# A change to a kernel

A Trainium2 kernel in raw Bass. Each change is traced through the code before it is run; then its result is given, and at the end why.

## The inputs

From the reference program:

~~~python
D_MODEL = 1024
BATCH = 1
SEQ = 512
DEPTH = 1
CTX_LEN = 256
GRID_W = 64
MIX_WIDTH = 2 * D_MODEL
SSD_DINNER = MIX_WIDTH // 2
SSD_HEADDIM = 64
SSD_HEADS = SSD_DINNER // SSD_HEADDIM
SSD_GROUPS = 2
SSD_STATE = 64
SSD_CHUNK = 128
SSD_CONV_CH = SSD_DINNER + 2 * SSD_GROUPS * SSD_STATE
GDN_WIDTH = MIX_WIDTH - SSD_DINNER
GDN_HEADDIM = 128
GDN_HEADS = GDN_WIDTH // GDN_HEADDIM
GDN_CHUNK = 64
GDN_CONV_CH = 3 * GDN_WIDTH
CONV_K = 5
N_DIR = 2
D_FF = 4 * D_MODEL
EPS = 1e-6
IN_SIZES = (SSD_DINNER, SSD_CONV_CH, N_DIR * SSD_HEADS, GDN_CONV_CH, GDN_WIDTH, N_DIR * GDN_HEADS, N_DIR * GDN_HEADS)
IN_DIM = sum(IN_SIZES)
_first_inputs = first_inputs
_narrow_inputs = first_inputs
DEPTH_2 = 2
MLA_HEADS = 8
QK_NOPE_DIM = 64
QK_ROPE_DIM = 32
V_HEAD_DIM = 64
Q_LORA_RANK = 384
KV_LORA_RANK = 256
ROPE_THETA = 10000.0
Q_BLOCK = 128
MLA_WIDTH = MLA_HEADS * V_HEAD_DIM
POOL_WINDOWS = (2, 4, 8, 16)
POOL_GROUP_DIM = 64
SG_HEADS = 4
SG_HEAD_DIM = 64
SG_CHUNK = 128
def setup_inputs(seed=0):
    out = dict(first_inputs(seed))
    for name, value in second_inputs(seed + 1).items():
        if name != "x":
            out[name + "_2"] = value
    return out
def setup_inputs(seed=0):
    import zlib
    import numpy as np
    out = dict(_drawn_inputs(seed))
    spreads = {}
    factors = {'ssd_D': 8.0,
     'mix_norm_2': 8.0,
     'q_norm_2': 8.0,
     'kv_norm_2': 8.0,
     'w_uq_2': 6.133,
     'pool_scale_2': 8.0,
     'sg_norm_2': 8.0,
     'b_s_2': 8.0,
     'ffn_norm_2': 7.516}
    for name, (base, spread) in spreads.items():
        noise = np.random.default_rng([zlib.crc32(name.encode()), seed]).standard_normal(out[name].shape)
        drawn = base * np.exp(spread * noise) if base else spread * noise
        out[name] = __import__('jax').numpy.asarray(drawn.astype(out[name].dtype))
    for name, factor in factors.items():
        out[name] = (out[name] * factor).astype(out[name].dtype)
    return out
~~~

## The kernel

This version passes the check below. Parts that the changes do not touch are left out, as marked.

~~~python
import numpy as np
from contextlib import ExitStack
import concourse.bass as bass
from concourse import mybir
F32, F32R, BF16, I32 = mybir.dt.float32, mybir.dt.float32r, mybir.dt.bfloat16, mybir.dt.int32
ACT = mybir.ActivationFunctionType
ALU = mybir.AluOpType
AX = mybir.AxisListType
P = 128
D = 1024
KB = D // P
CTX, LAT = 256, 512
# ... lines 13 to 24 left out
MH, MN = 8, 64
NEG = -1e30
CONVW = 2 + CTX + 2 + (LAT // ROW) * (ROW + 2)
def jobs():
# ... lines 29 to 31 left out
    for l in range(2):
        out += [(f"win{l}", 8, 12, 1), (f"uk{l}", 8, 1, 1), (f"uv{l}", 8, 1, 1), (f"uq{l}", 6, 4, 1),
# ... lines 34 to 38 left out
JOBS = jobs()
# ... lines 40 to 42 left out
        self.u0 = sum(j[2] for j in JOBS[:i])
        self.b0 = sum(j[2] // j[3] for j in JOBS[:i] if not j[0].startswith("uv"))
        self.next_kc = JOBS[i + 1][1] if i + 1 < len(JOBS) else None
JOB = {j[0]: Job(i) for i, j in enumerate(JOBS)}
# ... lines 47 to 78 left out
def layout(x, c, ctx, c_ctx, w_mod, b_mod, norm1_g, w_in, ssd_conv_w, ssd_conv_b, ssd_dt_bias, ssd_A_log,
# ... lines 80 to 107 left out
    for l in range(2):
# ... lines 109 to 112 left out
        cols = np.concatenate([np.concatenate([96 * h + 64 + r(16), 96 * h + 80 + r(16), 96 * h + 80 + r(16),
                                               96 * h + 64 + r(16), 96 * h + r(64)]) for h in range(MH)])
        def joined(w, n):
            return np.ascontiguousarray(w.reshape(-1, n, P, w.shape[2]).transpose(0, 2, 1, 3).reshape(-1, P, n * w.shape[2]))
        stream[f"uq{l}"] = joined(units(np.asarray(w_uq_2)[l], cols), 2)
        wk = np.asarray(w_ukv_2)[l]
        stream[f"uk{l}"] = joined(units(wk, np.concatenate([128 * h + r(64) for h in range(MH)])), 4)
        stream[f"uv{l}"] = joined(wk[:, np.concatenate([128 * h + 64 + r(64) for h in range(MH)])].reshape(2, P, 512), 2)
# ... lines 121 to 164 left out
        if self.per is not None and name in self.per:
# ... lines 166 to 182 left out
def build_kernel(nc, a, out):
    ctx = ExitStack()
    with ctx:
        base = 16512
        tensors = {}
        def at(name, kb, shape, dt=F32):
            tensors[name] = nc.alloc_sbuf_tensor_at(name, [shape[0], int(np.prod(shape[1:]))], dt, offset=base + int(kb * 1024))
            return tensors[name]
# ... lines 191 to 194 left out
        bank = [ctx.enter_context(nc.psum_tensor(f"bank{i}", [P, 512], F32)) for i in range(8)]
        raw = [at(f"raw{s}", 4 * s, (P, 1024)) for s in range(2)]
        whi = [at(f"whi{s}", 8 + 4 * s, (P, 1024), F32R) for s in range(2)]
        wlo = [at(f"wlo{s}", 16 + 4 * s, (P, 1024), F32R) for s in range(2)]
# ... lines 199 to 261 left out
        hi_ready, lo_ready, unit_done, out_taken = (sem(n) for n in ("hi_ready", "lo_ready", "unit_done", "out_taken"))
# ... lines 263 to 294 left out
        def pe_products(pe, need, u, k, out, rhi, rlo, kc, cols, start=True, stop=True, each=None):
            pe.wait_ge(hi_ready, u + 1)
            pe.wait_ge(lo_ready, u + 1)
            for s in range(kc):
                if each is not None:
                    need(each)
                w_hi, w_lo = whi[k][:, s * P:(s + 1) * P], wlo[k][:, s * P:(s + 1) * P]
# ... lines 302 to 304 left out
            mm.then_inc(unit_done, 1)
        def split_hi(act, u, k, kc):
            act.wait_ge(raw_loaded[k], 16 * (u // 2 + 1) if isinstance(u, int) else u * 8 + (16 - 8 * k))
            if not isinstance(u, int) or u >= 2:
                act.wait_ge(unit_done, u - 1)
            act.activation(whi[k][:, 0:kc * P], raw[k][:, 0:kc * P], ACT.Identity).then_inc(hi_ready, 1)
        def split_lo(dve, u, k, kc):
            dve.wait_ge(hi_ready, u + 1)
            if not isinstance(u, int) or u >= 2:
                dve.wait_ge(unit_done, u - 1)
            dve.tensor_tensor(wlo[k][:, 0:kc * P], raw[k][:, 0:kc * P], whi[k][:, 0:kc * P].bitcast(F32),
# ... lines 316 to 341 left out
        C, DB0, S, KD, PM, DT0, DT1, VN, QE, QKD, VB = ([at(f"{n}{q}", kb + 2 * q, (P, 512)) for q in range(4)] for n, kb in (
            ("C", 0), ("DB", 8), ("S", 36), ("KD", 52), ("PM", 140), ("DU", 148), ("DT1", 156), ("VN", 164), ("QE", 172),
            ("QKD", 180), ("VB", 188)))
# ... lines 345 to 406 left out
            return src.rearrange("p d c h -> p c d h"), gparts[:, a].rearrange("p (c d h) -> p c d h", c=c[1] - c[0], d=2)
        def rowcol(i, n=1):
            return ex(rowsel[:, i:i + 1], P)
        def ex(ap, n):
            return ap.broadcast_to((P, n))
        def b4(ap, n=4):
            return ap.unsqueeze(1).broadcast_to((P, n, ap.shape[1]))
        def h4(t, n=4):
            return t.rearrange("p (h t) -> p h t", h=n)
        def scal4(ap, w):
            return ap.unsqueeze(2).broadcast_to((P, ap.shape[1], w))
        rsy = [at(f"rsy{g}", 203.125 + 2 * g, (P, LAT)) for g in range(2)]
        ynb = [at(f"ynb{s}", kb, (P, 4 * LAT)) for s, kb in enumerate((44, 52))]
        yshi, yslo = at("yshi", 60, (P, KB * LAT), F32R), at("yslo", 140, (P, KB * LAT), F32R)
        yghi, yglo = at("yghi", 124, (P, KB * LAT), F32R), at("yglo", 164, (P, KB * LAT), F32R)
        gate = at("gate", 100, (P, KB * LAT))
        sqo, tmo, rso = ([at(f"{n}{s}", kb + 2 * s, (P, LAT)) for s in range(2)] for n, kb in (("sqo", 36), ("tmo", 40), ("rso", 52)))
        xr = at("xr", 180, (P, KB * LAT))
        bhi, blo = at("bhi", 36, (P, KB * LAT), F32R), at("blo", 52, (P, KB * LAT), F32R)
        ahi, alo = at("ahi", 68, (P, KB * LAT), F32R), at("alo", 84, (P, KB * LAT), F32R)
        sqr = [at(f"sqr{s}", 100 + 2 * s, (P, LAT)) for s in range(2)]
        rsx, rskv = at("rsx", 104, (P, LAT)), at("rskv", 106, (P, LAT))
        tt = [at(f"tt{s}", 108 + 2 * s, (P, LAT)) for s in range(2)]
        rt = [at(f"rt{s}", 112 + 2 * s, (P, LAT)) for s in range(2)]
        pf = at("pf", 116, (P, 12 * LAT))
        vts = at("vts", 116, (P, 8 * P))
        chi, clo = at("chi", 140, (P, 5 * LAT), F32R), at("clo", 150, (P, 5 * LAT), F32R)
        vh = at("vh", 160, (P, 4 * LAT))
        lnq = at("lnq", 160, (P, LAT))
        rv = [at(f"rv{s}", 164 + 2 * s, (P, LAT)) for s in range(2)]
        eb = [at(f"eb{s}", 168 + 2 * s, (P, LAT)) for s in range(3)]
        rb0, accy, ropeq = at("rb0", 168, (P, LAT)), at("accy", 170, (P, LAT)), at("ropeq", 172, (P, LAT))
        pt = [at(f"pt{s}", 174 + 2 * s, (P, LAT)) for s in range(2)]
        rq = at("rq", 174, (P, LAT))
        wsb = at("wsb", 178, (P, 4 * P))
        rope = at("rope", 196, (P, LAT))
        cntb = at("cntb", 198, (P, 2 * LAT))
        bsb = at("bsb", 202, (P, 2 * P))
        wpb = at("wpb", 203, (P, P))
        smal = at("smal", 203.5, (P, 9))
        rkt, lnt = at("rkt", 203.625, (P, 4)), at("lnt", 203.6875, (P, 4))
        lnb = at("lnb", 203.75, (P, LAT))
        accx = at("accx", 205.75, (P, LAT))
        fm = at("fm", 35.25, (P, 8))
        qh, kh = at("qh", 68, (P, MH * LAT)), at("kh", 84, (P, MH * LAT))
        px = [at(f"px{s}", kb, (P, 528)) for s, kb in enumerate((36, 38.0625, 40.125, 52, 54.0625))]
        accq, acckv = at("accq", 56.25, (P, LAT)), at("acckv", 60, (P, LAT))
        vsq = [at(f"vsq{s}", 62 + 2 * s, (P, LAT)) for s in range(2)]
        posb = at("posb", 140, (64, LAT), I32)
        ra, rb = (at(n, k, (64, LAT)) for n, k in (("ra", 142), ("rb", 144)))
        block_names = ("q_ready", "q_used", "t_ready", "t_hi", "t_lo", "back_loaded", "xr_loaded", "v_ready", "tab_loaded",
                  "rope_step", "rope_sin", "a_hi", "xsq_ready", "sq_added", "gln", "grs_ready",
                  "rb_ready", "c_hi",
                  "vt_copied", "u_gelu", "qk_ln",
                  "qk_rs", "uv_taken", "kr_copied",
                  "fin_pool", "out_stored")
        (q_ready, q_used, t_ready, t_hi, t_lo, back_loaded, xr_loaded, v_ready, tab_loaded,
         rope_step, rope_sin, a_hi, xsq_ready, sq_added, gln, grs_ready,
         rb_ready, c_hi,
         vt_copied, u_gelu, qk_ln,
         qk_rs, uv_taken, kr_copied,
         fin_pool, out_stored) = (sem(n) for n in block_names)
        s2_full, mx_ready, e_ready, pn_ready, tp_full, pt_ready, pv_done, pd_ready, pw_full, relu_ready, f_hi, f_lo, silu_ready, v_sq, v_sum_full, v_ln, v_rs, gv_ready, vt_full, ws_full, mix_t, mix_lo, qk_sum_full, uk_full, uq_full, kr_ready, ray_ready, tm_ready, fin_dve, gsum_full, c_lo, a_lo, taken, v_gelu, mix_hi, ra_ready = (
            gram_full, at_ready, dec_ready, kd_ready, gb_full, nv_ready, dr_full, zeroed, e5_full, pm_ready, cum_taken, gp_ready, row_parts, qsq_ready, qsum_full, ksq_ready, rk_ready, s_ready, ks_full, o_full, o_added, r_ready, s_full, ktm_full, egb_full, qe_ready, d64_ready, dt64_ready, dt_ready, p5_full, inv_done[0], inv_done[1], inv_done[2], y_taken, l_ready, sc_copied)
        s2_full_0, mx_ready_0, e_ready_0, pn_ready_0, tp_full_0, pt_ready_0, pv_done_0, pd_ready_0, pw_full_0, relu_ready_0, f_hi_0, f_lo_0, silu_ready_0, v_sq_0, v_sum_full_0, v_ln_0, v_rs_0, gv_ready_0, vt_full_0, ws_full_0, mix_t_0, mix_lo_0, qk_sum_full_0, uk_full_0, uq_full_0, kr_ready_0, ray_ready_0, tm_ready_0, fin_dve_0, gsum_full_0, c_lo_0, a_lo_0, taken_0, v_gelu_0, mix_hi_0, ra_ready_0 = (
            12, 24, 24, 20, 24, 24, 24, 8, 24, 48, 3, 2, 11, 8, 8, 8, 3, 20, 20, 16, 16, 20, 20, 20, 16, 16, 24, 24, 24, 24, 65, 65, 65, 8, 32, 4)
        def blk(t, b, n=1):
# ... lines 474 to 479 stand in the diff
        def ffn_jobs(l):
            return [(JOB[f"gu{l}{j}"], JOB[f"dn{l}{j}"]) for j in range(3)]
        width = [kc for _, kc, n, _ in JOBS for _ in range(n)]
        def next_width(u):
            return width[u + 2] if u + 2 < len(width) else None
        outs = [("wout", 8)] + [(f"{n}{j}", 8) for j in range(4) for n in ("up", "down")]
        for l in range(2):
            outs += [(f"win{l}", 12), (f"uk{l}", 4), (f"uq{l}", 8), (f"wo{l}", 8)]
            for j in range(3):
                outs += [(f"gu{l}{j}", JOB[f"gu{l}{j}"].n), (f"dn{l}{j}", 8)]
        first_out, _o = {}, 0
        for n, k in outs:
            first_out[n] = _o
            _o += k
        GROUP = {"wout": 0, "down3": 1, "wo0": 2, "dn02": 3, "wo1": 4, "dn12": 5}
        ring = {}
        for gr in range(6):
            for b in range(1, KB):
                for w in ("x", "y") if gr == 1 else ("x",):
                    ring[w, gr, b] = len(ring)
            if gr in (1, 3):
                for i in (1, 2, 4):
                    ring["c", gr // 2, i] = len(ring)
        def f_up(j, b):
            return 8 * j + b
        def f_gu(l, j, i):
            return 32 + 22 * l + 8 * j + i
# ... lines 507 to 509 left out
        def _(sp_):
# ... lines 511 to 520 left out
            def stream(job):
# ... lines 522 to 529 left out
                if True:
                    for j in range(job.n):
# ... lines 532 to 535 left out
                        for m in late_mods(j):
                            if m == 16:
                                sp_.wait_ge(lo_out, 2 * KB)
                            elif m >= 20:
# ... lines 540 to 545 left out
            stream(JOB["qkvx"])
            def zg_load(b):
                u = JOB["zg"].u0 + b
# ... lines 549 to 596 left out
            tail = [(job, j) for job in (JOB[j[0]] for j in JOBS[2:]) for j in range(job.n)]
# ... lines 598 to 624 left out
            def load_scores(t, q):
                if t > NCTX:
                    sp_.wait_ge(o_full, 4 * (t - NCTX - 1) + q + 1)
                elif q == 0:
# ... lines 629 to 639 left out
            after_zg = JOB["wout"].u0
# ... lines 641 to 646 left out
            sp_.wait_ge(unit_done, after_zg)
# ... lines 648 to 710 left out
        def _(pe):
# ... lines 712 to 734 left out
            job = JOB["qkvx"]
# ... lines 736 to 765 left out
            def block_products(u, s):
# ... lines 767 to 771 left out
                w_hi, w_lo = whi[k][:, s * P:(s + 1) * P], wlo[k][:, s * P:(s + 1) * P]
# ... lines 773 to 778 left out
            for s in range(KB):
                pe.wait_ge(lo_out, 2 * (s + 1))
                for u in range(2):
                    mm = block_products(u, s)
                    if s == KB - 1:
                        mm.then_inc(unit_done, 1)
            for u in range(2, job.n):
# ... lines 786 to 788 left out
                mm.then_inc(unit_done, 1)
# ... lines 790 to 850 left out
            def zg_half(b, half):
                u, k = JOB["zg"].u0 + b, b % 2
# ... lines 853 to 859 left out
                for s in range(4 * half, 4 * half + 4):
                    w_hi, w_lo = whi[k][:, s * P:(s + 1) * P], wlo[k][:, s * P:(s + 1) * P]
# ... lines 862 to 864 left out
                if half == 1:
                    mm.then_inc(unit_done, 1)
# ... lines 867 to 995 left out
            def key_rows(t, q):
                if t:
                    pe.wait_ge(s_ready, 4 * (t - 1) + q + 1)
                elif q < 2:
# ... lines 1000 to 1088 left out
            def passes(out, w_hi, w_lo, x_hi, x_lo, start, stop):
                pe.matmul(out, w_hi, x_hi, start=start, stop=False)
                pe.matmul(out, w_hi, x_lo, start=False, stop=False)
                return pe.matmul(out, w_lo, x_hi, start=False, stop=stop)
            def unit(u, o, hi, lo, order, ready=None, start=True, stop=True):
                k, dst = u % 2, bank[o % 2][:, :]
                pe.wait_ge(lo_ready, u + 1)
                if start and o >= 2:
                    pe.wait_ge(taken, taken_0 + o - 1)
                for n, s in enumerate(order):
# ... lines 1099 to 1101 left out
                    mm = passes(dst, whi[k][:, c], wlo[k][:, c], blk(hi, s), blk(lo, s), start and n == 0,
                                stop and n == len(order) - 1)
                mm.then_inc(unit_done, 1)
# ... lines 1105 to 1116 left out
            job = JOB["wout"]
            for k, (b, e) in enumerate(WOUT):
# ... lines 1119 to 1124 left out
                for s in range(KB):
                    if k == 0:
                        pe.wait_ge(t_lo, s + 1)
                    elif k == 6:
# ... lines 1129 to 1131 left out
                    mm = passes(dst, whi[u % 2][:, c], wlo[u % 2][:, c], blk(hi, s), blk(lo, s), e == 0 and s == 0,
                                e == 1 and s == KB - 1)
                mm.then_inc(unit_done, 1)
# ... lines 1135 to 1139 left out
            for j, (up, down) in enumerate(mlp_jobs()):
                for b in range(KB):
                    unit(up.u0 + b, first_out[up.name] + b, ahi, alo, blocks, (lambda s: (a_lo, a_lo_0 + s + 1)) if j + b == 0 else None)
                for b in range(KB):
                    unit(down.u0 + b, first_out[down.name] + b, bhi, blo, blocks, (lambda s: (f_lo, f_lo_0 + f_up(j, s) + 1)) if b == 0 else None)
            for l in range(2):
                g = 1 + 2 * l
                job, o = JOB[f"win{l}"], first_out[f"win{l}"]
                for i in range(12):
                    unit(job.u0 + i, o + i, ahi, alo, blocks, (lambda s: (a_lo, a_lo_0 + 8 * g + s + 1)) if i == 0 else None)
                    if i == 0:
                        if l == 0:
                            group_sum(g, accy, bank[6])
                        group_sum(g, accx, bank[7]).then_inc(gsum_full, 1)
                    elif i == 6:
# ... lines 1155 to 1161 left out
                    elif i == 7:
# ... lines 1163 to 1166 left out
                    elif i == 10:
# ... lines 1168 to 1172 left out
                                                  const("ident"))
                            mm.then_inc(vt_full, 1)
                u, o = JOB[f"uk{l}"].u0, first_out[f"uk{l}"]
                pe.wait_ge(lo_ready, u + 1)
                pe.wait_ge(c_lo, c_lo_0 + 5 * l + 5)
                for b in range(4):
                    pe.wait_ge(taken, taken_0 + o + b - 1)
                    for s in range(2):
                        c = slice((2 * b + s) * P, (2 * b + s + 1) * P)
                        mm = passes(bank[(o + b) % 2][:, :], whi[u % 2][:, c], wlo[u % 2][:, c], blk(chi, 3 + s), blk(clo, 3 + s), s == 0, s == 1)
                    mm.then_inc(unit_done if b == 3 else uk_full, 1)
                pe.wait_ge(vt_copied, 2 * l + 2)
                pe.wait_ge(tab_loaded, 32 + 48 * (l + 1))
                for b in range(2):
                    for e in range(2):
                        for c in range(4):
                            x = 2 * b + e
                            mm = pe.matmul(bank[2 + b][64 * e:64 * e + 64, c * P:(c + 1) * P],
                                           vts[:, (4 * b + c) * P + 64 * e:(4 * b + c) * P + 64 * e + 64], wsb[:, x * P:(x + 1) * P],
                                           start=True, stop=True)
                    mm.then_inc(ws_full, 1)
                u = JOB[f"uv{l}"].u0
                pe.wait_ge(lo_ready, u + 1)
                for t in range(4):
                    for s in range(2):
                        x = slice((3 + s) * LAT + t * P, (3 + s) * LAT + (t + 1) * P)
                        c = slice(s * LAT, (s + 1) * LAT)
                        pe.matmul(bank[4 + t][:, :], chi[:, x], whi[u % 2][:, c], start=(s == 0), stop=False)
# ... lines 1201 to 1233 stand in the diff
                        for e in range(2):
                            h = 2 * hp + e
                            mm = pe.matmul(bank[4 + hp % 2][64 * e:64 * e + 64, qb * P:(qb + 1) * P],
                                           vh[:, kb_ * LAT + h * 64:kb_ * LAT + (h + 1) * 64], pt[e][:, kb_ * P:(kb_ + 1) * P],
                                           start=(kb_ == 0), stop=(kb_ == 3))
                            if kb_ == 3:
# ... lines 1240 to 1245 stand in the diff
                        r = slice(64 * e, 64 * e + 64)
                        mm = pe.matmul(bank[7][r, :], wpb[r, b * 64:(b + 1) * 64], px[b][r, 0:LAT], start=True, stop=True)
                    mm.then_inc(pw_full, 1)
                scores(0)
                scores(1)
                for m in range(n_att):
                    if m + 2 < n_att:
                        scores(m + 2)
                    pe.wait_ge(pn_ready, pn_ready_0 + m0 + m + 1)
                    if m == 0:
                        pe.wait_ge(mix_lo, mix_lo_0 + 8 * l + 2)
                        pe.wait_ge(uv_taken, l + 1)
                    elif m >= 2:
                        pe.wait_ge(pt_ready, pt_ready_0 + m0 + m - 1)
                    for kb_ in range(4):
                        mm = pe.transpose(bank[(3, 6)[m % 2]][:, kb_ * P:(kb_ + 1) * P], eb[m % 3][:, kb_ * P:(kb_ + 1) * P], const("ident"))
                    mm.then_inc(tp_full, 1)
                    if m >= 2 and m % 2 == 0:
# ... lines 1264 to 1269 stand in the diff
                for b in range(KB):
                    unit(job.u0 + b, o + b, bhi, blo, tuple(place), (lambda s: (mix_lo, mix_lo_0 + 8 * l + place[s])) if b == 0 else None)
                g = 2 + 2 * l
                for j, (gu, dn) in enumerate(ffn_jobs(l)):
                    for b in range(gu.n):
                        unit(gu.u0 + b, first_out[gu.name] + b, ahi, alo, blocks, (lambda s: (a_lo, a_lo_0 + 8 * g + s + 1)) if j + b == 0 else None)
                        if j + b == 0:
                            group_sum(g, accx, bank[7]).then_inc(gsum_full, 1)
                    for b in range(KB):
                        unit(dn.u0 + b, first_out[dn.name] + b, bhi, blo, range(dn.kc),
                             (lambda s: (f_lo, f_lo_0 + f_gu(l, j, s) + 1)) if b == 0 else None)
            group_sum(5, accx, bank[7]).then_inc(gsum_full, 1)
        @block.scalar
        def _(act):
            need = Need(act)
            act.wait_ge(c_loaded, 16)
            for v in range(2):
                act.activation(c_rows[:, v * D:(v + 1) * D], c_rows[:, v * D:(v + 1) * D], ACT.Silu).then_inc(c_ready, 1)
            need(const_loaded, 32)
            need(x_loaded, 16)
            for b in range(KB):
                if b >= 2:
                    act.wait_ge(sq_used, b - 1)
                act.activation(sq[b % 2][:, :], v3(xt, KB)[:, b, :], ACT.Square).then_inc(sq_ready, 1)
            act.wait_ge(sq_used, KB)
            for bk, lo, hi in ((bank[5], 0, CTX), (bank[4], CTX, TOK)):
                act.activation(root[:, lo:hi], bk[:, 0:hi - lo], ACT.Ln, bias=EPS, scale=1.0 / D).then_inc(root_ready, 1)
            act.wait_ge(root_ready, 2)
            act.activation(rstd[:, :], root[:, :], ACT.Exp, scale=-0.5).then_inc(root_ready, 1)
            job = JOB["qkvx"]
# ... lines 1300 to 1309 left out
            def silu(u):
# ... lines 1311 to 1316 left out
                elif u < 24:
                    dst = sil
                elif u == 24:
# ... lines 1320 to 1347 left out
            for u in range(job.n + 2):
                if u < job.n:
                    act.wait_ge(unit_done, u + 1)
# ... lines 1351 to 1422 left out
            def query_square(h):
                if h == 0:
                    act.wait_ge(st_full, 10)
                elif h >= 2:
# ... lines 1427 to 1435 left out
            job = JOB["zg"]
            act.wait_ge(v_stored, 16)
            act.wait_ge(sil_ready, conv_ops(34))
            for b in range(16):
# ... lines 1440 to 1443 left out
                act.wait_ge(unit_done, b + job.u0 + 1)
# ... lines 1445 to 1505 left out
            def split(u):
                if next_width(u) is not None:
                    act.wait_ge(raw_loaded[u % 2], 16 * (u // 2 + 2))
                    act.wait_ge(unit_done, u + 1)
                    act.activation(whi[u % 2][:, 0:width[u + 2] * P], raw[u % 2][:, 0:width[u + 2] * P], ACT.Identity).then_inc(hi_ready, 1)
            def load_values(t, q):
# ... lines 1512 to 1514 left out
                elif t > 1:
# ... lines 1516 to 1543 left out
            split(JOB["wout"].u0 - 2)
            split(JOB["wout"].u0 - 1)
# ... lines 1546 to 1562 left out
            def stream_block(name, b):
                g = GROUP[name]
                act.wait_ge(taken, taken_0 + first_out[name] + b + 1)
# ... lines 1566 to 1568 left out
                if g == 1:
                    square(("y", g, b), blk(xr, b), accy, vc("final1", b, 1))
# ... lines 1571 to 1575 left out
            u0 = JOB["wout"].u0
# ... lines 1577 to 1594 left out
            split(u0)
            for h in range(GH):
# ... lines 1597 to 1601 left out
                if h % 2:
                    split(u0 + (h + 1) // 2)
            head_hi(GH - 1)
            for k in range(5, 16):
                split(u0 + k)
# ... lines 1607 to 1615 left out
            for j, (up, down) in enumerate(mlp_jobs()):
                for b in range(KB):
                    u, o = up.u0 + b, first_out[up.name] + b
                    split(u)
                    act.wait_ge(unit_done, u + 1)
                    act.activation(rt[b % 2][:, :], bank[o % 2][:, :], ACT.Relu).then_inc(relu_ready, 1)
                    act.wait_ge(taken, taken_0 + o + 1)
                    act.activation(blk(bhi, b), tt[b % 2][:, :], ACT.Identity).then_inc(f_hi, 1)
                for b in range(KB):
                    split(down.u0 + b)
# ... lines 1626 to 1630 left out
            for l in range(2):
# ... lines 1632 to 1635 left out
                job, o = JOB[f"win{l}"], first_out[f"win{l}"]
                for i in range(12):
                    split(job.u0 + i)
                    if i == 0:
                        group_rs(gr)
                        if l == 0:
# ... lines 1642 to 1644 left out
                            act.activation(rb0[:, :], lnb[:, :], ACT.Exp, scale=-0.5).then_inc(rb_ready, 1)
                    if i < 5:
                        act.wait_ge(taken, taken_0 + o + i + 1)
                        w = vc(f"qn{l}", i, 1) if i < 3 else vc(f"kvn{l}", i - 3, 1)
                        act.activation(blk(chi, i), blk(pf, i), ACT.Identity, scale=w).then_inc(c_hi, 1)
                        square(("c", l, i), blk(pf, i), accq if i < 3 else acckv)
                    elif i < 7:
                        b = i - 5
                        act.wait_ge(taken, taken_0 + o + i + 1)
# ... lines 1654 to 1656 left out
                    elif i == 8:
                        act.wait_ge(qk_sum_full, qk_sum_full_0 + l + 1)
                        act.activation(lnb[:, :], bank[6][:, :], ACT.Ln, bias=EPS, scale=1.0 / KVR)
                        act.activation(lnq[:, :], bank[7][:, :], ACT.Ln, bias=EPS, scale=1.0 / QR)
                        act.activation(lnt[:, :], bank[5][:, 0:4], ACT.Ln, bias=EPS, scale=1.0 / KVR).then_inc(qk_ln, 1)
                        act.wait_ge(qk_ln, l + 1)
                        act.activation(rskv[:, :], lnb[:, :], ACT.Exp, scale=-0.5)
                        act.activation(rq[:, :], lnq[:, :], ACT.Exp, scale=-0.5)
                        act.activation(rkt[:, :], lnt[:, :], ACT.Exp, scale=-0.5).then_inc(qk_rs, 1)
                        act.wait_ge(v_sum_full, v_sum_full_0 + l + 1)
                        act.wait_ge(qk_rs, l + 1)
                        for b, t in enumerate((lnb, lnq)):
                            act.activation(t[:, :], bank[2 + b][:, :], ACT.Ln, bias=EPS, scale=1.0 / 64).then_inc(v_ln, 1)
                        for b, t in enumerate((lnb, lnq)):
                            act.wait_ge(v_ln, v_ln_0 + 2 * l + b + 1)
                            act.activation(rv[b][:, :], t[:, :], ACT.Exp, scale=-0.5).then_inc(v_rs, 1)
                    elif i >= 10:
                        act.wait_ge(taken, taken_0 + o + i + 1)
                        act.activation(blk(pf, i), blk(pf, i), ACT.Gelu_apprx_tanh).then_inc(u_gelu, 1)
                for b in range(2):
                    act.wait_ge(vt_full, vt_full_0 + 2 * l + b + 1)
                    act.activation(vts[:, 4 * b * P:4 * (b + 1) * P], bank[4 + b][:, :], ACT.Identity).then_inc(vt_copied, 1)
                split(JOB[f"uk{l}"].u0)
                for b in range(2):
                    act.wait_ge(mix_t, mix_t_0 + 2 * l + b + 1)
                    act.activation(blk(bhi, 6 + b), rt[b][:, :], ACT.Identity).then_inc(mix_hi, 1)
                u = JOB[f"uv{l}"].u0
                split(u)
                act.wait_ge(unit_done, u + 1)
# ... lines 1686 to 1693 stand in the diff
                    act.wait_ge(tp_full, tp_full_0 + m0 + m + 1)
                    if m0 + m >= 2:
                        act.wait_ge(pv_done, pv_done_0 + m0 + m - 1)
                    act.activation(pt[m % 2][:, :], bank[(3, 6)[m % 2]][:, :], ACT.Identity).then_inc(pt_ready, 1)
                def out_hi(m):
                    act.wait_ge(pv_done, pv_done_0 + m0 + m + 1)
                    hp = m // 8
                    act.activation(blk(bhi, hp), bank[4 + hp % 2][:, :], ACT.Identity).then_inc(mix_hi, 1)
                def pooled_hi(b):
                    act.wait_ge(pw_full, pw_full_0 + 2 * l + b + 1)
                    act.activation(blk(bhi, 4 + b), bank[7][:, :], ACT.Identity, scale=vc(f"psc{l}", b, 1)).then_inc(mix_hi, 1)
                for m in range(n_att):
                    act.wait_ge(mx_ready, mx_ready_0 + m0 + m + 1)
                    if m >= 3:
                        act.wait_ge(tp_full, tp_full_0 + m0 + m - 2)
                    act.activation(eb[m % 3][:, :], bank[m % 3][:, :], ACT.Exp, bias=smal[:, m % 3:m % 3 + 1],
                                   accum_out=smal[:, 3 + m % 3:4 + m % 3]).then_inc(e_ready, 1)
                    if m >= 2:
# ... lines 1712 to 1717 stand in the diff
                copy_pt(n_att - 1)
                out_hi(n_att - 1)
                for b in range(KB):
                    split(JOB[f"wo{l}"].u0 + b)
                    stream_block(f"wo{l}", b)
                for j, (gu, dn) in enumerate(ffn_jobs(l)):
                    for b in range(gu.n):
                        o = first_out[gu.name] + b
                        split(gu.u0 + b)
                        if j + b == 0:
                            group_rs(2 + 2 * l)
                        act.wait_ge(taken, taken_0 + o + 1)
                        if b % 2 == 0:
                            act.activation(rt[1][:, :], rt[0][:, :], ACT.Silu).then_inc(silu_ready, 1)
                        else:
                            act.activation(blk(bhi, b // 2), tt[1][:, :], ACT.Identity).then_inc(f_hi, 1)
                    for b in range(KB):
                        split(dn.u0 + b)
                        if j == 2:
                            stream_block(dn.name, b)
            group_rs(5)
        @block.vector
        def _(dve):
            need = Need(dve)
            marked = [0]
            def after(ins):
                marked[0] += 1
                ins.then_inc(dve_done, 1)
# ... lines 1746 to 1804 left out
            job = JOB["qkvx"]
# ... lines 1806 to 1901 left out
            def inverse_steps(n):
# ... lines 1903 to 1909 left out
                elif n == 16:
# ... lines 1911 to 1936 left out
            def state_scaled(n):
# ... lines 1938 to 1940 left out
                elif n >= 2:
# ... lines 1942 to 1958 left out
            job = JOB["zg"]
# ... lines 1960 to 2020 left out
            dve.wait_ge(unit_done, JOB["wout"].u0)
# ... lines 2022 to 2091 left out
            def split(u):
                if next_width(u) is not None:
                    dve.wait_ge(hi_ready, u + 3)
                    dve.tensor_tensor(wlo[u % 2][:, 0:width[u + 2] * P], raw[u % 2][:, 0:width[u + 2] * P],
                                      whi[u % 2][:, 0:width[u + 2] * P].bitcast(F32), ALU.subtract).then_inc(lo_ready, 1)
            key_rows(0, 0)
            key_rows(0, 1)
            for t in range(NCH):
# ... lines 2100 to 2109 left out
                else:
                    split(JOB["wout"].u0 - 2)
                    split(JOB["wout"].u0 - 1)
# ... lines 2113 to 2149 left out
            def residual(name, b, u, scale=None, bk=None):
                o, g = first_out[name] + b, GROUP.get(name)
                bk = bk or bank[o % 2]
                dve.wait_ge(unit_done, u + 1)
                if scale is None:
                    dve.tensor_tensor(blk(xr, b), bk[:, :], blk(xr, b), ALU.add).then_inc(taken, 1)
                else:
                    dve.scalar_tensor_tensor(out=blk(xr, b), in0=bk[:, :], scalar=scale, in1=blk(xr, b), op0=ALU.mult,
                                             op1=ALU.add).then_inc(taken, 1)
                split(u)
# ... lines 2160 to 2163 left out
            u0 = JOB["wout"].u0
            for h in range(4):
                gated(h)
            split(u0)
            for h in range(4, GH):
                gated(h)
            for h in range(GH):
# ... lines 2171 to 2173 left out
                if h % 2:
                    split(u0 + (h + 1) // 2)
            head_lo(GH - 1)
            split(u0 + 5)
# ... lines 2178 to 2181 left out
            for b in range(6, KB):
                split(u0 + 2 * b)
# ... lines 2184 to 2202 left out
            def rope_part(n):
# ... lines 2204 to 2208 left out
                elif n == 1:
                    after(dve.tensor_scalar(ra[:, :], rb[:, :], 1.0 / two_pi, None, ALU.mult))
                    after(dve.tensor_copy(posb[:, :], ra[:, :]))
                elif n == 2:
                    after(dve.tensor_copy(ra[:, :], posb[:, :]))
                    reduced(c1)
                elif n == 3:
                    reduced(c2)
                    reduced(c3)
                elif n == 4:
                    after(dve.tensor_scalar(rb[:, :], rb[:, :], vc("freq", 1, 1)[0:64], None, ALU.add))
                    after(dve.tensor_scalar(ra[:, :], rb[:, :], float(np.pi), -two_pi, ALU.is_gt, ALU.mult))
                elif n == 5:
                    after(dve.tensor_tensor(rb[:, :], rb[:, :], ra[:, :], ALU.add))
                    after(dve.tensor_scalar(ra[:, :], rb[:, :], -float(np.pi), two_pi, ALU.is_lt, ALU.mult))
                elif n == 6:
                    after(dve.tensor_tensor(rb[:, :], rb[:, :], ra[:, :], ALU.add))
                    dve.tensor_scalar(ra[:, :], rb[:, :], 3.1415925, -3.1415925, ALU.min, ALU.max).then_inc(rope_step, 1)
            for j, (up, down) in enumerate(mlp_jobs()):
                for b in range(KB):
                    u, o, f = up.u0 + b, first_out[up.name] + b, f_up(j, b)
# ... lines 2230 to 2232 left out
                    dve.scalar_tensor_tensor(out=tt[b % 2][:, :], in0=bank[o % 2][:, :], scalar=0.0, in1=rt[b % 2][:, :], op0=ALU.max,
                                             op1=ALU.mult).then_inc(taken, 1)
                    split(u)
                    dve.wait_ge(f_hi, f_hi_0 + f + 1)
                    dve.tensor_tensor(blk(blo, b), tt[b % 2][:, :], blk(bhi, b).bitcast(F32), ALU.subtract).then_inc(f_lo, 1)
                for b in range(KB):
# ... lines 2239 to 2241 left out
                    elif j == 1 and b == 6:
                        need(rope_sin)
                        after(dve.tensor_scalar(rope[0:64, :], rb[:, :], vc("freq", 2, 1)[0:64], None, ALU.mult))
            for l in range(2):
                gr = 1 + 2 * l
                job, o = JOB[f"win{l}"], first_out[f"win{l}"]
                rs = rb0 if l == 0 else rsx
                for i in range(12):
                    u = job.u0 + i
                    if i == 0:
                        split(u)
                        if l == 0:
# ... lines 2254 to 2257 left out
                            dve.tensor_tensor(rb0[:, :], rb0[:, :], rsx[:, :], ALU.mult).then_inc(grs_ready, 1)
                        dve.wait_ge(grs_ready, gr + 1)
                    dve.wait_ge(unit_done, u + 1)
                    n = 64 if i == 7 else P
                    dve.tensor_tensor(blk(pf, i)[0:n, :], bank[(o + i) % 2][0:n, :], rs[0:n, :], ALU.mult).then_inc(taken, 1)
                    if i:
                        split(u)
                    if i < 5:
                        w = vc(f"qn{l}", i, 1) if i < 3 else vc(f"kvn{l}", i - 3, 1)
                        dve.wait_ge(c_hi, 5 * l + i + 1)
                        dve.scalar_tensor_tensor(out=blk(clo, i), in0=blk(pf, i), scalar=w, in1=blk(chi, i).bitcast(F32), op0=ALU.mult,
# ... lines 2269 to 2274 left out
                    if i == 7:
                        dve.wait_ge(taken, taken_0 + o + i + 1)
                        after(dve.tensor_tensor(rt[0][0:32, :], blk(pf, 7)[32:64, :], rope[32:64, :], ALU.mult))
                        after(dve.tensor_tensor(rt[1][0:32, :], blk(pf, 7)[0:32, :], rope[0:32, :], ALU.mult))
                        dve.tensor_tensor(tt[0][0:32, :], rt[0][0:32, :], rt[1][0:32, :], ALU.add)
                        dve.tensor_tensor(tt[0][32:64, :], rt[0][0:32, :], rt[1][0:32, :], ALU.add).then_inc(kr_ready, 1)
                    if i == 9:
                        dve.wait_ge(qk_rs, l + 1)
                        after(dve.scalar_tensor_tensor(out=ropeq[:, :], in0=rope[:, :], scalar=QS, in1=rq[:, :], op0=ALU.mult, op1=ALU.mult))
                        for b in range(2):
                            dve.wait_ge(v_rs, v_rs_0 + 2 * l + b + 1)
                            dve.scalar_tensor_tensor(out=blk(pf, 5 + b), in0=blk(pf, 5 + b), scalar=vc(f"sgn{l}", b, 1), in1=rv[b][:, :],
                                                     op0=ALU.mult, op1=ALU.mult).then_inc(gv_ready, 1)
                u, o = JOB[f"uk{l}"].u0, first_out[f"uk{l}"]
                for b in range(4):
                    if b < 3:
                        dve.wait_ge(uk_full, uk_full_0 + 3 * l + b + 1)
                    else:
                        dve.wait_ge(unit_done, u + 1)
                    bk = bank[(o + b) % 2]
                    dve.tensor_tensor(blk(kh, 2 * b)[64:P, :], bk[0:64, :], rskv[0:64, :], ALU.mult)
                    dve.tensor_tensor(blk(kh, 2 * b + 1)[64:P, :], bk[64:P, :], rskv[64:P, :], ALU.mult).then_inc(taken, 1)
                split(u)
                dve.wait_ge(tab_loaded, 32 + 48 * (l + 1))
                dve.wait_ge(u_gelu, 2 * l + 2)
                for b in range(2):
                    dve.wait_ge(ws_full, ws_full_0 + 2 * l + b + 1)
                    after(dve.tensor_tensor(h4(rt[b][:, :]), h4(bank[2 + b][:, :]), b4(bsb[:, b * P:(b + 1) * P]), ALU.add))
                    dve.tensor_tensor(rt[b][:, :], rt[b][:, :], blk(pf, 10 + b), ALU.mult).then_inc(mix_t, 1)
                split(JOB[f"uv{l}"].u0)
# ... lines 2305 to 2320 stand in the diff
                    dve.wait_ge(s2_full, s2_full_0 + m0 + m + 1)
                    dve.tensor_reduce(smal[:, m % 3:m % 3 + 1], bank[m % 3][:, :], AX.X, ALU.max, negate=True).then_inc(mx_ready, 1)
                maxima(0)
                maxima(1)
                for m in range(n_att):
                    dve.wait_ge(e_ready, e_ready_0 + m0 + m + 1)
                    after(dve.reciprocal(smal[:, 6 + m % 3:7 + m % 3], smal[:, 3 + m % 3:4 + m % 3]))
# ... lines 2328 to 2333 stand in the diff
                        dve.scalar_tensor_tensor(out=blk(blo, 4 + b), in0=bank[7][:, :], scalar=vc(f"psc{l}", b, 1),
                                                 in1=blk(bhi, 4 + b).bitcast(F32), op0=ALU.mult, op1=ALU.subtract).then_inc(mix_lo, 1)
                    if (m >= 4 and (m - 4) % 8 == 7) or m == n_att - 1:
                        hp = m // 8 - 1 if m < n_att - 1 else 3
                        dve.wait_ge(mix_hi, mix_hi_0 + 8 * l + 4 + hp + 1)
                        dve.tensor_tensor(blk(blo, hp), bank[4 + hp % 2][:, :], blk(bhi, hp).bitcast(F32), ALU.subtract).then_inc(mix_lo, 1)
                for b in range(KB):
                    residual(f"wo{l}", b, JOB[f"wo{l}"].u0 + b)
                for j, (gu, dn) in enumerate(ffn_jobs(l)):
                    for b in range(gu.n):
                        u, o, f = gu.u0 + b, first_out[gu.name] + b, f_gu(l, j, b // 2)
                        if j + b == 0:
                            split(u)
                            dve.wait_ge(grs_ready, 3 + 2 * l)
                        dve.wait_ge(unit_done, u + 1)
                        if b % 2 == 0:
                            dve.tensor_tensor(rt[0][:, :], bank[o % 2][:, :], rsx[:, :], ALU.mult).then_inc(taken, 1)
                            if j + b:
                                split(u)
                            dve.wait_ge(silu_ready, silu_ready_0 + f - 31)
                            after(dve.tensor_tensor(tt[0][:, :], rt[1][:, :], rsx[:, :], ALU.mult))
                        else:
                            dve.tensor_tensor(tt[1][:, :], tt[0][:, :], bank[o % 2][:, :], ALU.mult).then_inc(taken, 1)
                            split(u)
                            dve.wait_ge(f_hi, f_hi_0 + f + 1)
                            dve.tensor_tensor(blk(blo, b // 2), tt[1][:, :], blk(bhi, b // 2).bitcast(F32), ALU.subtract).then_inc(f_lo, 1)
                    for b in range(KB):
                        residual(dn.name, b, dn.u0 + b)
                        if dn.name == "dn12":
                            dve.wait_ge(taken, taken_0 + first_out["dn12"] + b + 1)
# ... lines 2364 to 2370 left out
        def _(pool):
# ... lines 2372 to 2380 left out
            pool.wait_ge(unit_done, JOB["wout"].u0)
            pool.wait_ge(lo_ready, JOB["wout"].u0)
# ... lines 2383 to 2411 left out
            def group(g):
                for b in range(1, KB):
                    add(("x", g, b), accx)
                    if g == 1:
                        add(("y", g, b), accy)
# ... lines 2417 to 2422 left out
            for l in range(2):
                group(1 + 2 * l)
                o = first_out[f"win{l}"]
                x, y0, y1 = px[2], px[3], px[4]
                pool.wait_ge(taken, taken_0 + o + 1)
# ... lines 2428 to 2432 left out
                pool.wait_ge(unit_done, JOB[f"uk{l}"].u0)
                pool.tensor_copy(kh[0:64, :].rearrange("p (h t) -> p h t", h=MH),
                                 tt[0][0:64, :].unsqueeze(1).broadcast_to((64, MH, LAT))).then_inc(kr_copied, 1)
# ... lines 2436 to 2465 left out
~~~

## The check

Each version is built for the chip and then run in the instruction-level simulator with its race detector on. The run must end, and the outputs must be finite and agree with the reference within bounds. A version can fail by a data race, a semaphore race, a deadlock, NaN or inf, wrong values, a read of memory that it has not written, or a refusal by the build. The simulator fills memory that was never written with NaN and refuses most reads of bytes that still belong to an earlier tile.

## Change 1, to the kernel above

~~~diff
--- before.py
+++ after.py
@@ -474,6 +474,9 @@
             return t[:, b * LAT:(b + n) * LAT] if isinstance(b, int) else t[:, bass.ds(b * LAT, n * LAT)]
         def pcol(t, b):
             return t[:, b:b + 1] if isinstance(b, int) else t[:, bass.ds(b, 1)]
+        QUERY_AT = {0: 2, 1: 3, 9: 4, 11: 5, 13: 6, 15: 7}
+        def query_bank(h):
+            return bank[(0, 1, 7, 5, 7, 7, 7, 7)[h]]
         QS = 1.0 / float(np.sqrt(np.float32(MN + RD)))
         def mlp_jobs():
             return [(JOB[f"up{j}"], JOB[f"down{j}"]) for j in range(4)]
@@ -1201,33 +1204,44 @@
                         pe.matmul(bank[4 + t][:, :], chi[:, x], wlo[u % 2][:, c], start=False, stop=False)
                         mm = pe.matmul(bank[4 + t][:, :], clo[:, x], whi[u % 2][:, c], start=False, stop=(s == 1))
                 mm.then_inc(unit_done, 1)
-                job, o = JOB[f"uq{l}"], first_out[f"uq{l}"]
-                for h in range(MH):
-                    u, e = job.u0 + h // 2, h % 2
+                def query_head(h):
+                    o = first_out[f"uq{l}"]
+                    u, e = JOB[f"uq{l}"].u0 + h // 2, h % 2
                     if e == 0:
                         pe.wait_ge(lo_ready, u + 1)
-                    pe.wait_ge(taken, taken_0 + o + h - 1)
+                    if h < 2:
+                        pe.wait_ge(taken, taken_0 + o + h - 1)
+                    elif h < 4:
+                        pe.wait_ge(uv_taken, l + 1)
+                    elif h == 4:
+                        pe.wait_ge(mix_lo, mix_lo_0 + 8 * l + 4)
+                    else:
+                        pe.wait_ge(taken, taken_0 + o + h)
                     for s in range(3):
                         c = slice((3 * e + s) * P, (3 * e + s + 1) * P)
-                        mm = passes(bank[(o + h) % 2][:, :], whi[u % 2][:, c], wlo[u % 2][:, c], blk(chi, s), blk(clo, s), s == 0, s == 2)
+                        mm = passes(query_bank(h)[:, :], whi[u % 2][:, c], wlo[u % 2][:, c], blk(chi, s), blk(clo, s), s == 0, s == 2)
                     mm.then_inc(unit_done if e else uq_full, 1)
+                query_head(0)
+                query_head(1)
                 n_att = 4 * MH
                 m0 = n_att * l
                 def scores(m):
                     h, qb = 2 * (m // 8) + m % 2, m % 8 // 2
                     if m == 0:
                         pe.wait_ge(kr_copied, l + 1)
-                    if m < 2:
-                        pe.wait_ge(taken, taken_0 + first_out[f"uq{l}"] + 7 + m)
-                    elif m == 2:
+                    if m % 8 < 2:
+                        pe.wait_ge(taken, taken_0 + first_out[f"uq{l}"] + h + 1)
+                    if m == 2:
                         pe.wait_ge(mix_lo, mix_lo_0 + 8 * l + 1)
-                    else:
+                    elif m > 2:
                         pe.wait_ge(e_ready, e_ready_0 + m0 + m - 2)
                     pe.matmul(bank[m % 3][:, :], qh[:, h * LAT + qb * P:h * LAT + (qb + 1) * P], blk(kh, h), start=True,
                               stop=True).then_inc(s2_full, 1)
                 def attend_pair(m):
                     hp, qb = m // 8, m % 8 // 2
                     pe.wait_ge(pt_ready, pt_ready_0 + m0 + m + 2)
+                    if m == 8:
+                        pe.wait_ge(taken, taken_0 + first_out[f"uq{l}"] + 4)
                     if m % 8 == 0 and m >= 16:
                         pe.wait_ge(mix_lo, mix_lo_0 + 8 * l + 4 + m // 8 - 1)
                     for kb_ in range(4):
@@ -1240,6 +1254,8 @@
                                 mm.then_inc(pv_done, 1)
                 def pooled(b):
                     pe.wait_ge(pd_ready, pd_ready_0 + 2 * l + b + 1)
+                    if b == 0:
+                        pe.wait_ge(taken, taken_0 + first_out[f"uq{l}"] + 3)
                     if b == 1:
                         pe.wait_ge(mix_lo, mix_lo_0 + 8 * l + 3)
                     for e in range(2):
@@ -1264,6 +1280,8 @@
                         attend_pair(m - 2)
                     if m in (3, 6):
                         pooled(m // 4)
+                    if m in QUERY_AT:
+                        query_head(QUERY_AT[m])
                 attend_pair(n_att - 2)
                 job, o = JOB[f"wo{l}"], first_out[f"wo{l}"]
                 place = {6: 1, 7: 2, 4: 3, 5: 4, 0: 5, 1: 6, 2: 7, 3: 8}
@@ -1686,8 +1704,7 @@
                 for t in range(4):
                     ins = act.activation(blk(vh, t), bank[4 + t][:, :], ACT.Identity, scale=rkt[:, t:t + 1])
                 ins.then_inc(uv_taken, 1)
-                for i in range(4):
-                    split(JOB[f"uq{l}"].u0 + i)
+                split(JOB[f"uq{l}"].u0)
                 n_att = 4 * MH
                 m0 = n_att * l
                 def copy_pt(m):
@@ -1712,6 +1729,8 @@
                         copy_pt(m - 2)
                     if m in (5, 8):
                         pooled_hi(m // 6)
+                    if m in (3, 13, 17):
+                        split(JOB[f"uq{l}"].u0 + {3: 1, 13: 2, 17: 3}[m])
                     if m >= 3 and (m - 3) % 8 == 7:
                         out_hi(m - 3)
                 copy_pt(n_att - 2)
@@ -2305,16 +2324,15 @@
                 for b in range(2):
                     dve.wait_ge(mix_hi, mix_hi_0 + 8 * l + b + 1)
                     dve.tensor_tensor(blk(blo, 6 + b), rt[b][:, :], blk(bhi, 6 + b).bitcast(F32), ALU.subtract).then_inc(mix_lo, 1)
-                job, o = JOB[f"uq{l}"], first_out[f"uq{l}"]
-                for h in range(MH):
-                    u = job.u0 + h // 2
+                def query_taken(h):
                     if h % 2 == 0:
                         dve.wait_ge(uq_full, uq_full_0 + 4 * l + h // 2 + 1)
                     else:
-                        dve.wait_ge(unit_done, u + 1)
-                    dve.tensor_tensor(blk(qh, h), bank[(o + h) % 2][:, :], ropeq[:, :], ALU.mult).then_inc(taken, 1)
-                    if h % 2:
-                        split(u)
+                        dve.wait_ge(unit_done, JOB[f"uq{l}"].u0 + h // 2 + 1)
+                    dve.tensor_tensor(blk(qh, h), query_bank(h)[:, :], ropeq[:, :], ALU.mult).then_inc(taken, 1)
+                query_taken(0)
+                query_taken(1)
+                split(JOB[f"uq{l}"].u0)
                 n_att = 4 * MH
                 m0 = n_att * l
                 def maxima(m):
@@ -2328,6 +2346,10 @@
                     dve.tensor_scalar(eb[m % 3][:, :], eb[m % 3][:, :], smal[:, 6 + m % 3:7 + m % 3], None, ALU.mult).then_inc(pn_ready, 1)
                     if m + 2 < n_att:
                         maxima(m + 2)
+                    if m - 1 in QUERY_AT:
+                        query_taken(QUERY_AT[m - 1])
+                    if m in (4, 14, 18):
+                        split(JOB[f"uq{l}"].u0 + {4: 1, 14: 2, 18: 3}[m])
                     if m in (5, 8):
                         b = m // 6
                         dve.wait_ge(mix_hi, mix_hi_0 + 8 * l + 2 + b + 1)
~~~

### Trace

1. The hunks in order.
 - `QUERY_AT = {0: 2, 1: 3, 9: 4, 11: 5, 13: 6, 15: 7}` and `query_bank`: heads 0..7 on banks 0,1,7,5,7,7,7,7.
 - PE: the loop of eight query products becomes `query_head(h)`, with new waits on `taken`, `uv_taken` and `mix_lo`. Heads 0 and 1 run before attention.
 - PE `scores`: a `taken` wait whenever `m % 8 < 2`.
 - PE `attend_pair`: a `taken` wait at m == 8.
 - PE `pooled(0)`: a `taken` wait.
 - PE loop: `query_head` at m = 0, 1, 9, 11, 13, 15.
 - ACT: one `split` before the loop, three inside at m = 3, 13, 17.
 - DVE: `query_taken` reads a bank and `ropeq`, writes `qh`. Heads 0 and 1 come before the loop, the rest at m = 1, 2, 10, 12, 14, 16. Splits move to m = 4, 14, 18.

2. Output numbers. `wout` 8 and four up/down pairs 64 give 72; `win0` is 72..83, `uk0` 84..87, `uq0` starts at o = 88, which is even. Heads 0 and 1 therefore keep banks 0 and 1. Head 0 waits for o-1 takens (uk block 2 read, bank 0) and head 1 for o takens (uk block 3 read, bank 1). Both banks are free.

3. Do score banks collide with queries? `scores(0)` waits for o+1 takens, so head 0 has left bank 0 and `qh` 0 is written. `scores(1)` waits for o+2. `scores(2)` on bank 2 waits for the first `mix_lo`, which follows the DVE read of bank 2. `scores(8)` has h = 2 and waits o+3; `scores(9)` waits o+4; m = 16, 17, 24, 25 wait o+5 to o+8. Since `elif m > 2` still runs for m = 8, the `e_ready` wait protecting bank m%3 stays. Closed.

4. Bank 7. Its occupants in order are uv t=3, head 2 (PE m=0), pooled 0 (m=3), pooled 1 (m=6), heads 4..7. Head 2 waits `uv_taken`. `pooled(0)` waits for o+3 takens, thus head 2 read. `pooled(1)` waits for `mix_lo` 3. Head 4 waits for `mix_lo` 8l+4, reached at DVE m=8 after both readers of pooled 1. Heads 5, 6, 7 wait for o+h takens, so the preceding head is read. No bank conflict here.

5. Bank 5. Head 3 waits `uv_taken`; the next user is `attend_pair(8)` at PE m=10 with o+4 takens, i.e. head 3 read. Heads 4 and later avoid it. Closed.

6. Weight slots. `split(u)` prepares unit u+2. uk's and uv's splits prepare uq units 0 and 1, `split(u0)` unit 2, and `split(u0+1)` unit 3. ACT at m=3 waits for `unit_done` u0+2, set by head 3 at PE m=1. ACT at m=13 waits for u0+3, set by head 5 at PE m=11. ACT at m=17 waits for u0+4, set by head 7 at PE m=15. DVE follows at m = 4, 14, 18 through `hi_ready`. Units 2 and 3 are therefore ready before PE m = 9 and 13.

7. Could it deadlock? Head 5 at PE m=11 needs DVE's m=10 read of head 4, which needs head 4 from PE m=9 and `maxima(12)` from `scores(12)`, issued at PE m=10. Head 7 at PE m=15 needs DVE's m=14 read of head 6, issued at PE m=13. DVE m=1 needs `scores(3)`, issued at PE m=1 after head 2. No cycle shows.

8. Lifetimes of the SBUF operands, since queries now run to PE m=15. `qh` is 68 to 84 KiB, shared with the finished `ahi`. `chi` blocks 0..2 cover 140 to 146 and `clo` blocks 0..2 cover 150 to 156; `vh` begins at 160, `eb` at 168 and `pt` at 174, so none of those reaches them.

9. The other operand of `query_taken` is `ropeq`: `dve.tensor_tensor(blk(qh, h), query_bank(h)[:, :], ropeq[:, :], ALU.mult)`. Its place is `ropeq = ... at("ropeq", 172, (P, LAT))`, 512 fp32 or 2 KiB, hence 172 to 174. The exponent buffers are `eb = [at(f"eb{s}", 168 + 2 * s, (P, LAT)) for s in range(3)]`, so `eb[2]` is at 168+4 = 172, also 172 to 174. The two are the same bytes. No hunk moves either, and `ropeq` is written once per layer, at i == 9 of `win`.

10. Is head 2's read ordered before the write of `eb[2]`? ACT at m=2 waits `mx_ready` for three maxima. DVE signals the third inside its m=0 trip, via `maxima(2)`. For m = 2 the `tp_full` wait is not taken (`if m >= 3`). ACT's earlier work at m=0 and 1 includes no wait on head 2 being taken. So `act.activation(eb[2][:, :], bank[2][:, :], ACT.Exp, ...)` may start once DVE finishes trip m=0 and ACT finishes its m=1 exponent.

11. Meanwhile `query_taken(2)` comes in DVE trip m=1, after the m=1 reciprocal, scaling and `maxima(3)`. Its waits are `e_ready` for two exponents, the third `s2_full`+1 count, and `uq_full`; none depends on exponent 2. Thus the ACT write of 172..174 and the DVE read of the same bytes have no order in either direction. The Trainium skill's overview of the architecture says engines run in parallel and synchronise only through semaphores, so queue position cannot supply the missing order.

12. Later trips are worse. DVE m=2 waits for `e_ready` 3, so exponent 2 has already replaced `ropeq`; DVE then scales `eb[2]` in place, and `query_taken(3)` multiplies bank 5 by probabilities. `query_taken(4)` to `query_taken(7)` at m = 10, 12, 14, 16 read whatever `eb[2]` holds, with further unordered exponents. Heads 2 to 7 would carry finite but wrong queries. In the old order all eight reads preceded `maxima(0)` on DVE, and through `mx_ready` every exponent; the change removes exactly that ordering.

13. Weighing. Banks, slots and counts close. The overlap of `ropeq` and `eb[2]` does not: the unordered pair in layer 0 exists on every schedule, at head 2, ahead of any comparison of outputs. The bytes were written, so NaN from unwritten memory is not expected. The race detector is expected to report first.

Verdict before the run: it fails with a data race (chance of passing: 3 in 100).

### Result

The version failed with a data race.

~~~text
RaceCondition: Single-core race (core 0)
READ(ropeq_267) without proper synchronization with prior op WRITE(eb2_264) which is Activation instruction #1022, but this READ is only synchronized with Activation instructions through #1021.
Prior Instruction I-15898 : ACT Activation wait:S[at_ready]>=27 out=[dt.float32@eb2_264_set:[[512, 128], [1, 512]], dt.float32@smal_276_set+5:[[9, 128], [1, 1]]] in=[dt.float32@bank2_set:[[512, 128], [1, 512]], dt.float32@smal_276_set+2:[[9, 128], [1, 1]], 1, 0] func=ActivationFunctionType.Exp  update:S[dec_ready]++1
Current Instruction I-19926 : DVE TensorTensor wait:S[egb_full]>=18 out=[dt.float32@qh_282_set+1024:[[4096, 128], [1, 512]]] in=[dt.float32@bank7_set:[[512, 128], [1, 512]], dt.float32@ropeq_267_set:[[512, 128], [1, 512]]] op=AluOpType.mult  update:S[inv_done2]++1
~~~

## Trying a fix

Steps 9 to 11 found this fault: `ropeq` and `eb[2]` both lie at 172 to 174 KiB. The READ(ropeq_267) is `query_taken(2)`, with bank7 as input and qh+1024 as output. The WRITE(eb2_264) is the unwaited third exponent, Activation instruction #1022.

~~~diff
--- before.py
+++ after.py
@@ -436,5 +436,5 @@
         rv = [at(f"rv{s}", 164 + 2 * s, (P, LAT)) for s in range(2)]
         eb = [at(f"eb{s}", 168 + 2 * s, (P, LAT)) for s in range(3)]
-        rb0, accy, ropeq = at("rb0", 168, (P, LAT)), at("accy", 170, (P, LAT)), at("ropeq", 172, (P, LAT))
+        rb0, accy, ropeq = at("rb0", 168, (P, LAT)), at("accy", 170, (P, LAT)), at("ropeq", 120, (P, LAT))
         pt = [at(f"pt{s}", 174 + 2 * s, (P, LAT)) for s in range(2)]
         rq = at("rq", 174, (P, LAT))
~~~

At 120 to 122 KiB `ropeq` takes block 2 of `pf`, just past `vts`. The ACT reads of that block precede `qk_rs`, which DVE awaits before writing `ropeq` at i == 9. The next layer rewrites the block on DVE after all `query_taken` calls. The risk is a left-out reader of block 2, or a second fault behind the first; the printed counts and bank waits closed on recounting, so passing is likely. Chance of passing: 86 in 100.

The patched version passed the check.

The run confirms that `ropeq` at 120 to 122 KiB clears the race and that no other fault follows in the simulator; the patched version was not run on a chip. The patch cures the overlap, adds no wait and keeps the whole change. It gives up block 2 of `pf` as spare space while `ropeq` is live. By the same printed uses, block 3 at 122 to 124 would likely serve as well.

## Why change 1 failed

Two engines that touch the same bytes, at least one of them writing, need a semaphore path between them; the Trainium skill's overview of the architecture says that engines synchronise only through semaphores. Before the change all eight reads stood ahead of `maxima(0)` on DVE, so `mx_ready` put every exponent behind them. A chip would be harmed too (not run): head 3 reads probabilities for rope factors on any schedule.

The trace in hindsight. Steps 9 to 11 decided it, and the run reported exactly their pair. Step 12 goes too far with "Heads 2 to 7 would carry finite but wrong queries": head 2 is wrong only if the exponent lands before or during its read, while heads 3 to 7 read replaced bytes on any schedule. The patched version, which differs only in the address of `ropeq`, passed and so supports the bank, slot and deadlock steps for the simulator. The outputs of the failing version were never compared, so the wrong values of step 12 remain unshown.

To carry over. When work is moved from before a loop into it, compare the byte range of each operand it still reads with the buffers the loop writes, and look for an order that puts the read before the overwrite of each shared range. Between two engines a semaphore must give that order. An order the other way round, as for head 3, is no race on that pair but still gives the wrong bytes.
